# A change to a kernel

A Trainium2 kernel in raw Bass. Each change is traced through the code before it is run; then its result is given, and at the end why.

## The inputs

From the reference program:

~~~python
D_MODEL = 1024
BATCH = 1
SEQ = 1024
DEPTH = 2
GRID_W = 64
HEAD_DIM = D_MODEL // 16
GROUP_W = 4 * HEAD_DIM
MIX_WIDTH = 4 * GROUP_W
N_HEADS_A = 4
N_KV_A = 2
GQA_GROUP = N_HEADS_A // N_KV_A
N_HEADS_B = 4
MLA_Q_RANK = 3 * HEAD_DIM
MLA_KV_RANK = 2 * HEAD_DIM
MLA_NOPE = HEAD_DIM
MLA_ROPE = HEAD_DIM // 2
MLA_V = HEAD_DIM
N_HEADS_C = 4
DIFF_QK = HEAD_DIM // 2
DIFF_V = HEAD_DIM
N_HEADS_D = 4
NA_ROWS_MAX = 8
NA_COLS = 16
D_FF = 4 * D_MODEL
Q_BLOCK = 128
ROPE_BASE = 10000.0
EPS = 1e-6
A_COLS = (N_HEADS_A + 2 * N_KV_A) * HEAD_DIM
B_COLS = MLA_Q_RANK + MLA_KV_RANK + MLA_ROPE
C_COLS = 3 * GROUP_W
D_COLS = 3 * GROUP_W
IN_COLS = A_COLS + B_COLS + C_COLS + D_COLS
SPLITS = (A_COLS, A_COLS + B_COLS, A_COLS + B_COLS + C_COLS)
kernel_name = 'hybrid_parallel_heads_encoder'
_drawn_inputs = setup_inputs
def setup_inputs(seed: int = 0) -> dict:
    key = jax.random.key(seed)
    ks = jax.random.split(key, 26)
    L = DEPTH
    def dense(k, fan_in, fan_out):
        return jax.random.normal(k, (L, fan_in, fan_out), jnp.float32) * fan_in ** -0.5
    def gain(k, dim):
        return 1.0 + 0.02 * jax.random.normal(k, (L, dim), jnp.float32)
    def small(k, shape, sc):
        return sc * jax.random.normal(k, shape, jnp.float32)
    return {
        'x': jax.random.normal(ks[0], (BATCH, SEQ, D_MODEL), jnp.float32),
        'norm_mix_pre': gain(ks[1], D_MODEL),
        'norm_mix_post': gain(ks[2], D_MODEL),
        'norm_mlp_pre': gain(ks[3], D_MODEL),
        'norm_mlp_post': gain(ks[4], D_MODEL),
        'w_in': dense(ks[5], D_MODEL, IN_COLS),
        'a_q_norm': gain(ks[6], HEAD_DIM),
        'a_k_norm': gain(ks[7], HEAD_DIM),
        'b_cq_norm': gain(ks[8], MLA_Q_RANK),
        'b_ckv_norm': gain(ks[9], MLA_KV_RANK),
        'b_w_uq': dense(ks[10], MLA_Q_RANK, N_HEADS_B * (MLA_NOPE + MLA_ROPE)),
        'b_w_ukv': dense(ks[11], MLA_KV_RANK, N_HEADS_B * (MLA_NOPE + MLA_V)),
        'c_lambda_q1': small(ks[12], (L, DIFF_QK), 0.1),
        'c_lambda_k1': small(ks[13], (L, DIFF_QK), 0.1),
        'c_lambda_q2': small(ks[14], (L, DIFF_QK), 0.1),
        'c_lambda_k2': small(ks[15], (L, DIFF_QK), 0.1),
        'd_rel_bias': small(ks[16], (L, N_HEADS_D, 2 * NA_ROWS_MAX - 1, 2 * NA_COLS - 1), 0.1),
        'g_out_a': gain(ks[17], GROUP_W),
        'g_out_b': gain(ks[18], GROUP_W),
        'g_out_c': gain(ks[19], DIFF_V),
        'g_out_d': gain(ks[20], GROUP_W),
        'w_out': dense(ks[21], MIX_WIDTH, D_MODEL),
        'w_up': dense(ks[22], D_MODEL, D_FF),
        'w_down': dense(ks[23], D_FF, D_MODEL),
    }
def setup_inputs(seed=0):
    import zlib
    import numpy as np
    out = dict(_drawn_inputs(seed))
    spreads = {}
    factors = {'norm_mix_post': 2.98,
     'norm_mlp_pre': 3.546,
     'norm_mlp_post': 3.646,
     'a_q_norm': 7.639,
     'a_k_norm': 7.103,
     'b_cq_norm': 8.0,
     'b_ckv_norm': 3.879,
     'c_lambda_q2': 3.657,
     'c_lambda_k2': 2.975,
     'g_out_a': 5.992,
     'g_out_b': 6.314,
     'g_out_c': 8.0,
     'g_out_d': 6.119}
    for name, (base, spread) in spreads.items():
        noise = np.random.default_rng([zlib.crc32(name.encode()), seed]).standard_normal(out[name].shape)
        drawn = base * np.exp(spread * noise) if base else spread * noise
        out[name] = __import__('jax').numpy.asarray(drawn.astype(out[name].dtype))
    for name, factor in factors.items():
        out[name] = (out[name] * factor).astype(out[name].dtype)
    return out
~~~

## The kernel

This version passes the check below. Parts that the changes do not touch are left out, as marked.

~~~python
from contextlib import ExitStack
import itertools
import math
import numpy as np
import concourse.bass as bass
from concourse import mybir
ALU = mybir.AluOpType
ACT = mybir.ActivationFunctionType
AX_X = mybir.AxisListType.X
F32 = mybir.dt.float32
F32R = mybir.dt.float32r
P = 128
SEQ, D, DEPTH = 1024, 1024, 2
NT = SEQ // P
KT = D // P
HALF = 512
HD = 64
GRID_W = 64
NHEAD = 4
B_Q, B_KV, B_ROPE = 3 * HD, 2 * HD, HD // 2
# ... lines 21 to 25 left out
NA_R, NA_C = 8, 16
REL_C = 2 * NA_C - 1
REL_R = 2 * NA_R - 1
# ... lines 29 to 32 left out
REL_PAD = 256
REL_ROW = REL_N + 2 * REL_PAD
GRID_H = SEQ // GRID_W
STRIP = P // GRID_H
# ... lines 37 to 95 left out
def build(nc, a, out):
    with ExitStack() as ctx:
        S = Sems(ctx, nc)
# ... lines 99 to 112 left out
        h_hi = sb(ctx, "h_hi", [P, KT, SEQ], F32R)
# ... lines 114 to 165 left out
        def front_stage(w, vec, wa_h, wa_l, opening):
            TURN_LAG, VALUE_LAG = 2, 4
            N_ALL = NHEAD * NT
# ... lines 169 to 171 left out
            with ExitStack() as c, nc.Block() as block:
# ... lines 173 to 192 left out
                nmax = cm.take("nmax_c", [P, 2 * N_ALL])
                z = cm.take("z_c", [P, 2, N_ALL])
                rz = cm.take("rz_c", [P, 2, N_ALL])
                weight = cm.take("weight_c", [P, N_ALL])
# ... lines 197 to 206 left out
                vt = arena((80, 88)).take("v_out", [P, 2, 2 * NHEAD, P], F32R)
                a_raw = [arena(span).take(f"a_row_raw{j}", [P, A_FIRST // 2, HALF]) for j, span in enumerate(((28, 34), (36, 42)))]
                u_ps = ps(c, "u_ps_p", [P, 4, HALF])
                t_ps = ps(c, "t_ps_p", [P, 4, HALF])
# ... lines 211 to 220 left out
                def x_turned(t):
                    return pair_of_banks(t_ps, 2 * (t % 2))
                def unit_out(u):
                    return pair_of_banks(u_ps, 2 * u) if u < 2 else pair_of_banks(t_ps, 0)
                def unit_scale(u):
                    return 1.0 if u % 2 else c_scale[:, u // 2:u // 2 + 1] if u < 4 else -HD ** -0.5
                def s_ps(r):
                    return pair_of_banks(u_ps, 2 * r)
# ... lines 229 to 235 stand in the diff
                    return (slice(None), n // 2 % 2, slice(b * NT // 2, (b + 1) * NT // 2),
                            slice(n % 2 * P, (n % 2 + 1) * P))
# ... lines 238 to 253 stand in the diff
                    return a_raw[r // 3][:, r % 3, :]
                @block.sync
                def _(sp):
# ... lines 257 to 275 left out
                    def spill_fill(i):
                        sp.wait_ge(S["fill_lo"], i + 1)
                        spill_half(LEAD + i // 2, i % 2)
# ... lines 279 to 362 left out
                    spill_fill(0)
                    unit(6)
                    spill_fill(1)
                    spill_fill(2)
# ... lines 367 to 382 stand in the diff
                        sp.wait_ge(S[f"spilled{j}"], 32 * UNITS)
                    for j in range(2):
                        sp.wait_ge(S[f"c_spilled{j}"], 16 * NHEAD // 2)
# ... lines 386 to 435 left out
                def _(pe):
# ... lines 437 to 469 left out
                    for i in range(4 if opening else 2, NT):
                        if i >= 4:
                            pe.wait_ge(S["row_taken"], i - 3)
                        for k in range(KT):
                            row_product(i, k)
                    for u in range(LEAD):
                        pe.wait_ge(S["w_lo"], u + 1)
                        if u < 2:
                            pe.wait_ge(S["row_taken"], NT - 2 + 2 * u)
                        for k in range(KT):
                            last = part_products(unit_out(u), u_h[u % 3][:, k, :], u_l[u % 3][:, k, :], h_hi[:, k, :],
                                                 h_lo[:, k, :], k == 0, k == KT - 1)
                        last.then_inc(S["gemm_done"], 1)
                    def fill(i, lo, hi):
# ... lines 484 to 491 stand in the diff
                            last = nc.tensor.matmul(fill_ps(i), wt[u % 3][:, k, :], x_[:, k, half(i)], start=(at == 0),
                                                    stop=(at == 3 * KT - 1))
                        if hi == 3 * KT:
                            last.then_inc(S["fill_done"], 1)
                    def scores(n, r):
# ... lines 497 to 499 left out
                        else:
                            pe.wait_ge(S["exp_done"], 2 * n + r - 1)
                        if t == 0 and r == 0:
                            pe.wait_ge(S[f"head_landed{h % 2}"], 16 * 9 * (h // 2 + 1))
                        for at in (0, HALF):
                            last = nc.tensor.matmul(s_ps(r)[:, at:at + HALF], ops[h % 2]["q_s"][:, r, tokens(t)],
                                                    ops[h % 2]["k_s"][:, r, at:at + HALF], start=True, stop=True)
                        last.then_inc(S["scores_done"], 1)
                    def turn(n, b):
# ... lines 509 to 514 left out
                        transposes(pe, t_ps[:, b, :], lambda k: first[:, n % 3, (4 * b + k) * P:(4 * b + k + 1) * P], 4) \
                            .then_inc(S["ptr_done"], 1)
                    def values(g, part):
                        if part == 0:
                            pe.wait_ge(S["pt_lo"], 4 * g + 4)
                            if g == 0:
                                pe.wait_ge(S["fill_lo"], 2)
# ... lines 522 to 555 left out
                def _(act):
                    def row_high(r):
# ... lines 558 to 561 left out
                        nc.scalar.activation(wv_h[:, r, :], row_source(r), ACT.Copy).then_inc(S["row_hi"], 1)
                    def a_row_high(r):
# ... lines 564 to 568 left out
                        nc.scalar.activation(wa_h[:, r, :], a_source(r), ACT.Copy).then_inc(S["row_hi"], 1)
# ... lines 570 to 576 left out
                    def unit_weight_high(u):
# ... lines 578 to 582 left out
                        nc.scalar.activation(u_h[u % 3][:, :, :], u_raw[:, :, :], ACT.Copy).then_inc(S["w_hi"], 1)
                    def unit_high(u):
# ... lines 585 to 593 left out
                        nc.scalar.activation(st_h[:, :], unit_out(u), ACT.Copy, scale=unit_scale(u)).then_inc(S["hi_done"], 1)
                    def fill_high(i):
                        u = LEAD + i // 2
                        act.wait_ge(S["fill_done"], i + 1)
                        act.wait_ge(S[f"spilled{i % 2}"], 32 * u)
                        nc.scalar.activation(st_h[:, half(i)], fill_ps(i), ACT.Copy, scale=unit_scale(u)) \
                            .then_inc(S["fill_hi"], 1)
# ... lines 601 to 608 left out
                    def h_high(t):
                        act.wait_ge(S["x_turned"], t + 1)
                        nc.scalar.activation(h_hi[:, :, tokens(t)], by_feature(x_turned(t)),
                                             ACT.Copy).then_inc(S["h_hi_done"], 1)
# ... lines 613 to 633 left out
                    def exponential(n, r):
# ... lines 635 to 641 left out
                        nc.scalar.activation(dst, s_ps(r), ACT.Exp, scale=-1.0, bias=nmax[:, e:e + 1],
                                             accum_out=z[:, r, n:n + 1]).then_inc(S["exp_done"], 1)
                    def scale_sum(n):
                        if n == 0:
                            act.wait_ge(S["lam_done"], 1)
                        act.wait_ge(S["exp_done"], 2 * n + 1)
                        nc.scalar.activation(weight[:, n:n + 1], z[:, 0, n:n + 1], ACT.Copy, scale=lam) \
                            .then_inc(S["lam_scaled"], 1)
                    def high(n, b):
# ... lines 651 to 653 left out
                        nc.scalar.activation(pt_h[place(n, b)], turned(b), ACT.Copy).then_inc(S["pt_hi"], 1)
                    def lift(g):
# ... lines 656 to 658 left out
                        nc.scalar.activation(ot[:, :], ot_ps, ACT.Copy).then_inc(S["ot_done"], 1)
# ... lines 660 to 674 left out
                    unit_high(0)
                    unit_weight_high(3)
                    unit_high(1)
# ... lines 678 to 690 stand in the diff
                            exponential(n + 1, 0)
                        if 0 <= n - TURN_LAG < N_ALL:
                            high(n - TURN_LAG, 1)
                        if n + 1 < N_ALL:
# ... lines 695 to 701 left out
                        if n == N_ALL + 1:
                            a_row_high(0)
                        if n == N_ALL + 2:
# ... lines 705 to 707 left out
                def _(dve):
# ... lines 709 to 713 left out
                    def value_low(t):
                        dve.wait_ge(S["v_hi"], t + 1)
                        nc.vector.tensor_tensor(vt[:, t % 2, :, HD:P], u_ps[:, t % 4, :].rearrange("p (h d) -> p h d", d=HD),
                                                vt[:, t % 2, :, 0:HD], ALU.subtract).then_inc(S["v_lo"], 1)
                        dve.wait_ge(S["v_lo"], t + 1)
                        dve.sem_inc(S["row_taken"], 1)
# ... lines 720 to 724 left out
                    def unit_low(u):
                        dve.wait_ge(S["hi_done"], u + 1)
                        low_part(st_l[:, :], unit_out(u), st_h[:, :], u).then_inc(S["lo_done"], 1)
                    def fill_low(i):
                        dve.wait_ge(S["fill_hi"], i + 1)
                        low_part(st_l[:, half(i)], fill_ps(i), st_h[:, half(i)], LEAD + i // 2).then_inc(S["fill_lo"], 1)
# ... lines 731 to 765 left out
                    def weigh(n):
                        dve.wait_ge(S["exp_done"], 2 * n + 2)
# ... lines 768 to 790 left out
                    dve.wait_ge(S["lam_exp"], 1)
                    after(nc.vector.tensor_tensor(lam, ls[:, 1:2], ls[:, 0:1], ALU.subtract))
                    after(nc.vector.tensor_tensor(lam, lam, li[:, 0:1], ALU.subtract))
# ... lines 794 to 807 stand in the diff
                            maximum(n + 1, 1)
                        s = n - VALUE_LAG
                        if s >= 1 and s % 2 == 0:
                            divide(s // 2 - 1)
                        if 0 <= n - TURN_LAG < N_ALL:
# ... lines 813 to 815 left out
        def rows_stage(w, vec, wq, wkv, A, B, w1_h, w1_l):
# ... lines 817 to 820 left out
            with ExitStack() as c, nc.Block() as block:
                bw = arena((64, 80))
                bw_h = bw.take("bh_w_h", [P, 3, NHEAD, P], F32R)
                bw_l = bw.take("bh_w_l", [P, 3, NHEAD, P], F32R)
# ... lines 825 to 831 left out
                at = arena((104, 128))
                gc_q = at.take("cos_q", [P, NT, HD])
                gs_q = at.take("sin_q", [P, NT, HD])
                gc_k = at.take("cos_k", [P, NT, HD])
                gs_k = at.take("sin_k", [P, NT, HD])
                sq = at.take("a_sq", [P, 2, 6 * HD])
                xn = at.take("a_xn", [P, 6, HD])
                t1 = at.take("a_t1", [P, 6, HD])
                t2 = at.take("a_t2", [P, 6, HD])
                res = at.take("a_res", [P, 2, 6, 2, HD])
                g_a = at.take("a_gain", [P, 2, HD])
                ss = at.take("a_ss", [P, 2, 6])
                row_raw = arena((128, 132)).take("w_row_raw", [P, 2, HALF])
                bw_raw = arena((128, 134)).take("bh_w_raw", [P, 3, NHEAD, P])
# ... lines 846 to 864 left out
                u_ps = ps(c, "u_ps_p", [P, 4, HALF])
                t_ps = ps(c, "t_ps_p", [P, 2, SEQ])
# ... lines 867 to 872 left out
                    return r // KT, r % KT
                def row_source(q):
# ... lines 875 to 880 stand in the diff
                    return unit_out(g).rearrange("p (t e d) -> p t e d", t=4, e=NHEAD)
                @block.sync
                def _(sp):
# ... lines 884 to 902 left out
                    for k, rows in enumerate(w_rows[0:2]):
                        q_rows = wq[k * P:k * P + rows]
                        nope = bw_raw[0:rows, k, 0:2, :].rearrange("p u (h d) -> p (u h) d", h=2)
                        rope = bw_raw[0:rows, k, 2, :].rearrange("p (e d) -> p e d", e=NHEAD)
                        swap = bw_raw[0:rows, k, 3, :].rearrange("p (e d) -> p e d", e=NHEAD)
# ... lines 908 to 934 left out
                    sp.wait_ge(S["stack_landed"], 16 * (2 + 2 * NHEAD))
# ... lines 936 to 953 left out
                def _(pe):
                    def row_product(i, k):
                        hi, lo = row_dst[i // NT]
                        n = row_width[i // NT]
                        for x, wt in ((h_hi, hi), (h_hi, lo), (h_lo, hi)):
                            last = nc.tensor.matmul(u_ps[:, i % 4, 0:n], x[:, k, tokens(i)], wt[:, k, :],
                                                    start=(k == 0 and x is h_hi and wt is hi),
                                                    stop=(k == KT - 1 and x is h_lo))
                        if k == KT - 1:
                            last.then_inc(S["row_done"], 1)
                    def turn_back(j):
                        if j >= 2:
                            pe.wait_ge(S["back_lo"], j - 1)
                        if j < NT:
                            pe.wait_ge(S["res_done"], j + 1)
                            transposes(pe, t_ps[:, j % 2, :], lambda h: res[:, j % 2, h].rearrange("p a d -> p (a d)"), 6) \
                                .then_inc(S["back_done"], 1)
                        else:
                            pe.wait_ge(S["b_res"], j - NT + 1)
                            transposes(pe, t_ps[:, j % 2, :], lambda k: xb[:, j % 2, k * P:(k + 1) * P], 3) \
                                .then_inc(S["back_done"], 1)
# ... lines 975 to 979 left out
                    for i in range(2, 2 * NT):
                        if i == NT:
                            pe.wait_ge(S["row_lo"], N_ROWS)
                        if i >= 4:
                            pe.wait_ge(S["row_taken"], i - 3)
                        for k in range(KT):
                            row_product(i, k)
                        turn_back(i - 2)
                    def unit_half(j):
                        o, tok = u_ps[:, j, :], slice(j * HALF, (j + 1) * HALF)
                        for k in range(KT):
                            for wt, x in ((u_h, h_hi), (u_h, h_lo), (u_l, h_hi)):
                                last = nc.tensor.matmul(o, wt[:, k, :], x[:, k, tok], start=(k == 0 and x is h_hi and wt is u_h),
                                                        stop=(k == KT - 1 and wt is u_l))
                        return last
                    pe.wait_ge(S["w_lo"], 1)
# ... lines 996 to 1003 stand in the diff
                            last = part_products(dst, bw_h[0:rows, k, j, :], bw_l[0:rows, k, j, :],
                                                 b_h[0:rows, k, :], b_l[0:rows, k, :], k == 0, k == 1)
                        return last
                    def key_unit(j, dst):
                        return part_products(dst, bw_h[:, 2, j, :], bw_l[:, 2, j, :], b_h[:, 2, :], b_l[:, 2, :], True, True)
                    def value_tiles(g, dst):
                        wv_h, wv_l = (x[:, 2, 2:4, :].rearrange("p u d -> p (u d)") for x in (bw_h, bw_l))
                        for i in range(4):
                            out_cols = dst[:, i * 2 * P:(i + 1) * 2 * P]
                            for x, wt in ((b_h, wv_h), (b_h, wv_l), (b_l, wv_h)):
                                last = nc.tensor.matmul(out_cols, x[:, 2, tokens(4 * g + i)], wt,
                                                        start=(x is b_h and wt is wv_h), stop=(x is b_l))
# ... lines 1016 to 1033 stand in the diff
                        part, k = row_of(q)
                        act.wait_ge(S[f"row_landed{q % 2}"], 16 * (q // 2 + 1))
                        nc.scalar.activation(row_dst[part][0][:, k, :], row_source(q), ACT.Copy).then_inc(S["row_hi"], 1)
                    def a_square(t):
# ... lines 1038 to 1040 left out
                        nc.scalar.activation(sq[:, t % 2, :], u_ps[:, t % 4, 0:6 * HD], ACT.Square) \
                            .then_inc(S["square_done"], 1)
                        nc.scalar.activation(A["v_s"][:, :, t, 0:HD],
                                             u_ps[:, t % 4, 6 * HD:NA].rearrange("p (k d) -> p k d", k=2), ACT.Copy) \
# ... lines 1045 to 1048 left out
                    def back_high(j):
                        act.wait_ge(S["back_done"], j + 1)
                        if j < NT:
                            nc.scalar.activation(A["q_h"][:, :, tokens(j)],
                                                 t_ps[:, j % 2, 0:HALF].rearrange("p (h n) -> p h n", h=4),
                                                 ACT.Copy, scale=HD ** -0.5)
                            nc.scalar.activation(A["k_s"][:, :, tokens(j)],
                                                 t_ps[:, j % 2, HALF:6 * P].rearrange("p (h n) -> p h n", h=2),
                                                 ACT.Copy).then_inc(S["back_hi"], 1)
                        else:
                            nc.scalar.activation(b_h[:, :, tokens(j)],
                                                 t_ps[:, j % 2, 0:3 * P].rearrange("p (h n) -> p h n", h=3),
                                                 ACT.Copy).then_inc(S["back_hi"], 1)
                    def b_square(t):
                        act.wait_ge(S["row_done"], NT + t + 1)
                        x = u_ps[:, t % 4, :]
# ... lines 1065 to 1070 left out
                    def b_weights_high():
                        act.wait_ge(S["copy_landed"], 16 * 10)
                        for k, rows in enumerate(w_rows):
                            nc.scalar.activation(bw_h[0:rows, k, :, :], bw_raw[0:rows, k, :, :], ACT.Copy) \
                                .then_inc(S["bw_hi"], 1)
                    def rope_high():
                        act.wait_ge(S["rope_done"], 1)
                        nc.scalar.activation(rope_h[:, :], roped[:, :], ACT.Copy).then_inc(S["rope_hi"], 1)
                    def query_high(e):
                        act.wait_ge(S["q_gemm"], e // 2 + 1)
                        nc.scalar.activation(B["q_h"][0:HD, e, :], t_ps[e % 2 * HD:(e % 2 + 1) * HD, e // 2, :], ACT.Copy,
# ... lines 1082 to 1088 stand in the diff
                        nc.scalar.activation(head_values(g)[:, :, :, 0:HD], value_products(g), ACT.Copy) \
                            .then_inc(S["tt_hi"], 1)
                    row_high(0)
# ... lines 1092 to 1101 left out
                    for t in range(NT):
# ... lines 1103 to 1105 left out
                            b_weights_high()
                        if t == 3:
                            act.wait_ge(S["w_landed"], 16)
# ... lines 1109 to 1114 stand in the diff
                    head_values_high(1)
# ... lines 1116 to 1123 stand in the diff
                    def after(ins):
                        step[0] += 1
                        ins.then_inc(S["dve_step"], 1)
# ... lines 1127 to 1141 left out
                    def a_sums(t):
                        dve.wait_ge(S["square_done"], t + 1)
                        if t >= 2:
                            dve.wait_ge(S["row_taken"], t - 1)
                        nc.vector.tensor_reduce(ss[:, t % 2, :], sq[:, t % 2, :].rearrange("p (h d) -> p h d", d=HD),
                                                AX_X, ALU.add).then_inc(S["sum_done"], 1)
                    def a_norm(t):
                        dve.wait_ge(S["a_v_hi"], t + 1)
                        nc.vector.tensor_tensor(A["v_s"][:, :, t, HD:P],
                                                u_ps[:, t % 4, 6 * HD:NA].rearrange("p (k d) -> p k d", k=2),
# ... lines 1152 to 1154 left out
                        nc.vector.tensor_tensor(xn[:, :, :], u_ps[:, t % 4, 0:6 * HD].rearrange("p (h d) -> p h d", d=HD),
                                                ss[:, t % 2, :].unsqueeze(2).to_broadcast([P, 6, HD]), ALU.mult) \
                            .then_inc(S["row_taken"], 1)
                        dve.wait_ge(S["row_taken"], t + 1)
# ... lines 1159 to 1174 left out
                    def back_low(j):
                        dve.wait_ge(S["back_hi"], j + 1)
                        if j < NT:
                            nc.vector.scalar_tensor_tensor(out=A["q_l"][:, :, tokens(j)],
                                                           in0=t_ps[:, j % 2, 0:HALF].rearrange("p (h n) -> p h n", h=4),
                                                           scalar=HD ** -0.5, in1=A["q_h"][:, :, tokens(j)],
                                                           op0=ALU.mult, op1=ALU.subtract)
                            nc.vector.tensor_tensor(A["k_s"][HD:P, :, tokens(j)],
                                                    t_ps[HD:P, j % 2, HALF:6 * P].rearrange("p (h n) -> p h n", h=2),
                                                    A["k_s"][HD:P, :, tokens(j)], ALU.subtract).then_inc(S["back_lo"], 1)
                        else:
                            nc.vector.tensor_tensor(b_l[:, :, tokens(j)],
                                                    t_ps[:, j % 2, 0:3 * P].rearrange("p (h n) -> p h n", h=3),
                                                    b_h[:, :, tokens(j)], ALU.subtract).then_inc(S["back_lo"], 1)
                    def b_norm(t):
                        x = u_ps[:, t % 4, :]
                        k0 = B_Q + B_KV
# ... lines 1192 to 1197 left out
                        nc.vector.scalar_tensor_tensor(out=xb[:, t % 2, 2 * P:3 * P], in0=x[:, B_Q:k0],
                                                       scalar=b_st[:, 1, t:t + 1], in1=g_b[:, B_Q:k0],
                                                       op0=ALU.mult, op1=ALU.mult)
                        counted(nc.vector.tensor_tensor(b_t1[:, :], x[:, k0:k0 + B_ROPE], cos_b[:, t, :], ALU.mult))
                        counted(nc.vector.tensor_tensor(b_t2[:, 0:half], x[:, k0 + half:k0 + B_ROPE], sin_b[:, t, 0:half],
                                                        ALU.mult))
                        counted(nc.vector.tensor_tensor(b_t2[:, half:B_ROPE], x[:, k0:k0 + half],
                                                        sin_b[:, t, half:B_ROPE], ALU.mult))
                        dve.wait_ge(S["dve_step"], step[0])
                        dve.sem_inc(S["row_taken"], 1)
                        nc.vector.tensor_tensor(xb[:, t % 2, B_Q:B_Q + B_ROPE], b_t1[:, :], b_t2[:, :], ALU.add) \
# ... lines 1209 to 1215 stand in the diff
                                                             in1=cs[:, 1, :], op0=ALU.mult, op1=ALU.mult))
                        nc.vector.tensor_tensor(roped[:, :], roped[:, :], t_ps[:, 1, :], ALU.add) \
                            .then_inc(S["rope_done"], 1)
# ... lines 1219 to 1222 left out
                    def query_low(e):
                        dve.wait_ge(S["q_hi"], e + 1)
                        nc.vector.scalar_tensor_tensor(out=B["q_l"][0:HD, e, :],
                                                       in0=t_ps[e % 2 * HD:(e % 2 + 1) * HD, e // 2, :], scalar=QK ** -0.5,
                                                       in1=B["q_h"][0:HD, e, :], op0=ALU.mult, op1=ALU.subtract) \
# ... lines 1228 to 1234 stand in the diff
                        nc.vector.tensor_tensor(head_values(g)[:, :, :, HD:P], value_products(g),
                                                head_values(g)[:, :, :, 0:HD], ALU.subtract).then_inc(S["tt_lo"], 1)
                    tables()
# ... lines 1238 to 1243 left out
                    dve.wait_ge(S["gain_landed"], 16 * 4)
                    for t in range(NT):
                        b_norm(t)
# ... lines 1247 to 1252 stand in the diff
                    head_values_low(0)
                    rope_low()
# ... lines 1255 to 1262 stand in the diff
            n_groups = n_all // 2
            kmax = max(t[1] for t in tiles)
            base_of = [min(tiles[i][0], tiles[i + 1][0]) for i in range(0, NT, 2)]
# ... lines 1266 to 1273 left out
            with ExitStack() as c, nc.Block() as block:
# ... lines 1275 to 1281 left out
                t_ps = ps(c, f"t_ps_{tag}", [P, 2, HALF])
                ot_ps = ps(c, f"ot_ps_{tag}", [P, HALF])
                o_ps = ps(c, f"o_ps_{tag}", [P, NT, HD])
                if fetch is not None:
# ... lines 1286 to 1289 left out
                def _(pool):
                    clear_last(pool)
                    if pool_work is not None:
# ... lines 1293 to 1304 left out
                def _(pe):
                    def scores(n):
                        m, i = seq(n)
                        first, cnt = tiles[i][0:2]
                        if n >= 2:
                            pe.wait_ge(S["exp_done"], n - 1)
# ... lines 1311 to 1318 left out
                    def turn(n):
                        m, i = seq(n)
                        pe.wait_ge(S["exp_done"], n + 1)
# ... lines 1322 to 1367 left out
                def _(act):
                    def split(n):
# ... lines 1370 to 1374 left out
                        for p, k0, k1 in pieces(n):
                            act.wait_ge(S["ptr_done"], p + 1)
                            nc.scalar.activation(pt_h[:, g % 2, off + k0:off + k1, j * P:(j + 1) * P],
                                                 turned(p, k0, k1),
                                                 ACT.Copy).then_inc(S["pt_hi"], 1)
# ... lines 1380 to 1385 left out
                    def exponential(n):
# ... lines 1387 to 1390 left out
                        nc.scalar.activation(prob[:, n % 2, 0:cnt * P], s_ps[:, n % 2, 0:cnt * P], ACT.Exp,
                                             scale=1.0 if tiles[n % NT][2] is None else -1.0, bias=nmax[:, n:n + 1], accum_out=z[:, n:n + 1]) \
                            .then_inc(S["exp_done"], 1)
# ... lines 1394 to 1402 left out
                def _(dve):
# ... lines 1404 to 1420 left out
                    def split(n):
# ... lines 1422 to 1424 left out
                        for p, k0, k1 in pieces(n):
                            dve.wait_ge(S["pt_hi"], p + 1)
                            at = (slice(None), g % 2, slice(off + k0, off + k1), slice(j * P, (j + 1) * P))
# ... lines 1428 to 1446 left out
        def window_stage(mem, maps, tiles, mix_cols, mix, fetch, values_landed):
# ... lines 1448 to 1459 left out
            with ExitStack() as c, nc.Block() as block:
# ... lines 1461 to 1467 left out
                t_ps = ps(c, "t_ps_d", [P, 2, HALF])
# ... lines 1469 to 1484 left out
                def _(pe):
                    def scores(n):
                        m, i = n // NT, n % NT
                        first, cnt = tiles[i][0:2]
                        if n >= DEEP:
                            pe.wait_ge(S["exp_done"], n - DEEP + 1)
# ... lines 1491 to 1495 left out
                    def turn(n):
                        pe.wait_ge(S["exp_done"], n + 1)
# ... lines 1498 to 1541 left out
                def _(act):
                    def exponential(n):
# ... lines 1544 to 1547 left out
                        nc.scalar.activation(prob[:, n % DEEP, 0:cnt * P], s_ps[:, n % DEEP, 0:cnt * P], ACT.Exp,
                                             scale=-1.0, bias=nmax[:, n:n + 1], accum_out=z[:, n:n + 1]) \
                            .then_inc(S["exp_done"], 1)
                    def high(n):
# ... lines 1552 to 1555 left out
                        nc.scalar.activation(pt_h[place(n)], turned(n), ACT.Copy).then_inc(S["pt_hi"], 1)
# ... lines 1557 to 1607 left out
        for layer in range(DEPTH):
# ... lines 1609 to 1616 left out
            B = {"q_h": h_hi[:, 0:NHEAD, :], "k_h": h_hi[:, NHEAD:2 * NHEAD, :],
# ... lines 1618 to 1696 left out
            def fetch_biases(sp):
# ... lines 1698 to 1700 left out
                for h in range(NHEAD):
                    for s in range(3):
                        at = REL_PAD + h * REL_R * REL_C + (NA_R - 1) * REL_C + NA_C - 1 + (s - 1) * STRIP
# ... lines 1704 to 1707 left out
            def fetch_ab(sp):
# ... lines 1709 to 1713 left out
                sp.wait_ge(S["c_landed"], 16 * NHEAD)
            def mask_bias(pool):
                pool.wait_ge(S["const_landed"], 16)
                pool.wait_ge(S["bias_landed"], 16 * 3 * NHEAD)
# ... lines 1718 to 1770 left out
            with ExitStack() as c, nc.Block() as block:
# ... lines 1772 to 1819 left out
                def _(pe):
                    def turn_mix(t):
                        pe.wait_ge(S["norm_done"], t + 1)
                        if t >= 1:
                            pe.wait_ge(S["tt_lo"], t)
# ... lines 1825 to 1843 left out
                    pe.wait_ge(S["tt_lo"], 1)
# ... lines 1845 to 1853 left out
                    for t in range(1, NT):
                        pe.wait_ge(S["tt_lo"], t + 1)
# ... lines 1856 to 1866 left out
                def _(act):
# ... lines 1868 to 1874 left out
                    def mix_high(t):
                        act.wait_ge(S["tt_done"], t + 1)
                        nc.scalar.activation(h_hi[:, :, t * P:(t + 1) * P], by_feature(m_ps),
                                             ACT.Copy).then_inc(S["tt_hi"], 1)
# ... lines 1879 to 1895 left out
                    def high(s):
                        ks = slice(0, KT) if s < NT // 2 else HIGH
                        act.wait_ge(S["tr_done"], s + 1)
                        nc.scalar.activation(h_f[:, ks, s * P:(s + 1) * P], by_feature(h_ps)[:, ks, :],
                                             ACT.Copy).then_inc(S["hi_done"], 1)
# ... lines 1901 to 1927 left out
                def _(dve):
# ... lines 1929 to 1955 left out
                    def mix_low(t):
                        dve.wait_ge(S["tt_hi"], t + 1)
                        nc.vector.tensor_tensor(h_lo[:, :, t * P:(t + 1) * P], by_feature(m_ps),
                                                h_hi[:, :, t * P:(t + 1) * P], ALU.subtract) \
                            .then_inc(S["tt_lo"], 1)
# ... lines 1961 to 2028 left out
            with ExitStack() as c, nc.Block() as block:
                RING = 8
                NG = NPAIR // 2
                N_ALL = 7 * NG
# ... lines 2033 to 2106 left out
                def _(sp):
# ... lines 2108 to 2128 left out
                    def residual(t):
# ... lines 2130 to 2133 left out
                        if t == HT + 2:
                            sp.wait_ge(S["d_lo"], N_ALL - 2)
# ... lines 2136 to 2168 left out
                    sp.wait_ge(S["d_lo"], N_ALL)
# ... lines 2170 to 2252 left out
                def _(act):
                    def tok_block_high(j):
                        src, _, ks, tok = tok_blocks[j]
                        nc.scalar.activation(hc_h[:, j], src[:, ks, tok], ACT.Copy).then_inc(S["hc_hi"], 1)
                    def weight_high(x):
# ... lines 2258 to 2264 left out
                        nc.scalar.activation(w_h[:, x % RING], weight_block(x), ACT.Copy).then_inc(S["w_hi"], 1)
                    def copy_product(m, j, dst, sem):
# ... lines 2267 to 2269 left out
                        nc.scalar.activation(dst, bank(m, bank_of[j]), ACT.Copy).then_inc(S[sem], 1)
# ... lines 2271 to 2275 left out
                    def high(n):
# ... lines 2277 to 2281 left out
                        nc.scalar.activation(g_h[:, n % 4], dn_raw[:, n % 3], ACT.Copy).then_inc(S["d_hi"], 1)
# ... lines 2283 to 2343 left out
                    def tok_high(s):
# ... lines 2345 to 2347 left out
                        nc.scalar.activation(h_hi[:, :, s * P:(s + 1) * P], by_feature(turned(s)),
                                             ACT.Copy).then_inc(S["hi_done"], 1)
# ... lines 2350 to 2586 left out
~~~

## The check

Each version is built for the chip and then run in the instruction-level simulator with its race detector on. The run must end, and the outputs must be finite and agree with the reference within bounds. A version can fail by a data race, a semaphore race, a deadlock, NaN or inf, wrong values, a read of memory that it has not written, or a refusal by the build. The simulator fills memory that was never written with NaN and refuses most reads of bytes that still belong to an earlier tile.

## Change 1, to the kernel above

~~~diff
--- before.py
+++ after.py
@@ -229,7 +229,8 @@
                 ot_ps = t_ps[:, 2, 0:2 * P]
                 o_ps = t_ps[:, 2, 2 * P:2 * P + 2 * HD].rearrange("p (t d) -> p t d", t=2)
                 def fill_ps(i):
-                    return t_ps[:, 2 if i == 1 else 3, :]
+                    return t_ps[:, 2, :] if i == 1 else u_ps[:, i - 6, :] if i >= 6 else t_ps[:, 3, :]
+                FILL_AFTER = {2: 1, 3: 3, 4: 4, 5: 5}
                 def turned(b):
                     return t_ps[:, b, :].rearrange("p (k n) -> p k n", k=NT // 2)
                 def place(n, b):
@@ -238,16 +239,15 @@
                 def half(i):
                     return slice(i % 2 * HALF, (i % 2 + 1) * HALF)
                 def fill_part(n):
-                    if n < 2:
-                        return 2, 12 * n, 12 * n + 12
-                    if 4 <= n < 28 and (n - 4) % 6 < 5:
-                        at = (n - 4) % 6
-                        return (n - 4) // 6 + 3, 5 * at, min(5 * at + 5, 3 * KT)
-                    if n in (32, 33):
-                        return 7, 12 * (n - 32), 12 * (n - 31)
+                    if n in (0, 33, 34):
+                        return 2 if n == 0 else n - 27, 0, 3 * KT
+                    if n in (2, 3, 31, 32):
+                        at = 12 * (n % 2) if n < 4 else 12 * (n - 31)
+                        return 3 if n < 4 else 5, at, at + 12
+                    if 6 <= n < 30 and n % 2 == 0:
+                        return 4, n - 6, n - 4
                     return None
-                def fill_taken(n):
-                    return n if n in (1, 2) else (n - 9) // 6 + 3 if 4 <= n < 28 and n % 6 == 3 else 7 if n == 34 else None
+                FILLS_TAKEN = {1: (1, 2), 4: (3,), 29: (4,), 33: (5,), 34: (6,), 35: (7,)}
                 def row_source(r):
                     return rows_first[:, r, :] if r < ROWS_FIRST else v_raw[:, r % 2, :]
                 def a_source(r):
@@ -367,16 +367,16 @@
                     spill_fill(3)
                     load_head(2)
                     spill_mix(0)
-                    spill_fill(4)
                     load_head(3)
                     spill_mix(1)
-                    spill_fill(5)
-                    spill_fill(6)
                     spill_mix(2)
+                    spill_fill(4)
                     sp.wait_ge(S["max_done"], 2 * N_ALL)
                     sp.wait_ge(S["fill_done"], 4)
                     for r in range(A_FIRST):
                         sp.dma_start(a_source(r), w[r * P:(r + 1) * P, A0:A0 + 8 * HD]).then_inc(S[f"a_row_landed{r // 2}"], 16)
+                    spill_fill(5)
+                    spill_fill(6)
                     spill_fill(7)
                     spill_mix(3)
                     for j in range(2):
@@ -484,8 +484,10 @@
                         u = LEAD + i // 2
                         if lo == 0:
                             pe.wait_ge(S["w_lo"], u + 1)
-                            if i >= 2:
-                                pe.wait_ge(S["fill_lo"], 1 if i == 2 else i)
+                            if i in FILL_AFTER:
+                                pe.wait_ge(S["fill_lo"], FILL_AFTER[i])
+                            if i >= 6:
+                                pe.wait_ge(S["exp_done"], 2 * N_ALL)
                         for at in range(lo, hi):
                             k, j = at // 3, at % 3
                             wt, x_ = ((u_h, h_hi), (u_h, h_lo), (u_l, h_hi))[j]
@@ -678,13 +680,13 @@
                     unit_weight_high(4)
                     unit_high(2)
                     unit_weight_high(5)
+                    fill_high(0)
                     exponential(0, 0)
                     exponential(0, 1)
                     scale_sum(0)
-                    fill_high(0)
                     for n in range(N_ALL + VALUE_LAG):
-                        if fill_taken(n) is not None:
-                            fill_high(fill_taken(n))
+                        for i in FILLS_TAKEN.get(n, ()):
+                            fill_high(i)
                         if 0 <= n - TURN_LAG < N_ALL:
                             high(n - TURN_LAG, 0)
                         if n + 1 < N_ALL:
@@ -794,14 +796,14 @@
                     dve.sem_inc(S["lam_done"], 1)
                     for u in range(LEAD):
                         unit_low(u)
+                    fill_low(0)
                     maximum(0, 0)
                     maximum(0, 1)
-                    fill_low(0)
                     for n in range(N_ALL + VALUE_LAG + 1):
                         if n + 1 < N_ALL:
                             maximum(n + 1, 0)
-                        if fill_taken(n) is not None:
-                            fill_low(fill_taken(n))
+                        for i in FILLS_TAKEN.get(n, ()):
+                            fill_low(i)
                         if n < N_ALL:
                             weigh(n)
                         if n + 1 < N_ALL:
@@ -875,6 +877,8 @@
                     return row_raw[:, q % 2, 0:row_width[row_of(q)[0]]]
                 def unit_out(u):
                     return u_ps[:, 2 * (u % 2):2 * (u % 2) + 2, :].rearrange("p a n -> p (a n)")
+                def key_bank(j):
+                    return unit_out(1) if j == 0 else t_ps[:, 0, :]
                 def head_values(g):
                     return B["v_s"][:, :, 4 * g:4 * g + 4, :].rearrange("p e t d -> p t e d")
                 def value_products(g):
@@ -996,8 +1000,8 @@
                     pe.wait_ge(S["row_taken"], 2 * NT - 2)
                     unit_half(0)
                     turn_back(2 * NT - 2)
+                    turn_back(2 * NT - 1)
                     unit_half(1).then_inc(S["unit_done"], 1)
-                    turn_back(2 * NT - 1)
                     def query_unit(j, dst):
                         for k in range(2):
                             rows = w_rows[k]
@@ -1016,18 +1020,18 @@
                         return last
                     pe.wait_ge(S["bw_lo"], 3)
                     pe.wait_ge(S["back_lo"], 2 * NT)
-                    query_unit(2, t_ps[:, 0, :])
+                    pe.wait_ge(S["row_taken"], 2 * NT)
+                    for j in range(2):
+                        key_unit(j, key_bank(j)).then_inc(S["kv_gemm"], 1)
                     query_unit(3, t_ps[:, 1, :]).then_inc(S["rope_gemm"], 1)
-                    pe.wait_ge(S["row_taken"], 2 * NT)
+                    pe.wait_ge(S["k_lo"], NHEAD)
+                    query_unit(2, t_ps[:, 0, :]).then_inc(S["rope_gemm"], 1)
                     pe.wait_ge(S["unit_lo"], 1)
                     for g in range(2):
                         value_tiles(g, unit_out(g)).then_inc(S["tt_done"], 1)
                     pe.wait_ge(S["rope_done"], 1)
                     for j in range(2):
                         query_unit(j, t_ps[:, j, :]).then_inc(S["q_gemm"], 1)
-                    for j in range(2):
-                        pe.wait_ge(S["tt_lo"], j + 1)
-                        key_unit(j, unit_out(j)).then_inc(S["kv_gemm"], 1)
                 @block.scalar
                 def _(act):
                     def row_high(q):
@@ -1082,7 +1086,7 @@
                                              scale=QK ** -0.5).then_inc(S["q_hi"], 1)
                     def key_high(e):
                         act.wait_ge(S["kv_gemm"], e // 2 + 1)
-                        nc.scalar.activation(B["k_h"][0:HD, e, :], unit_out(e // 2)[e % 2 * HD:(e % 2 + 1) * HD], ACT.Copy) \
+                        nc.scalar.activation(B["k_h"][0:HD, e, :], key_bank(e // 2)[e % 2 * HD:(e % 2 + 1) * HD], ACT.Copy) \
                             .then_inc(S["k_hi"], 1)
                     def head_values_high(g):
                         act.wait_ge(S["tt_done"], g + 1)
@@ -1109,6 +1113,8 @@
                             nc.scalar.activation(u_h[:, :, :], u_raw[:, :, :], ACT.Copy).then_inc(S["w_hi"], 1)
                     back_high(2 * NT - 2)
                     back_high(2 * NT - 1)
+                    for e in range(NHEAD):
+                        key_high(e)
                     act.wait_ge(S["unit_done"], 1)
                     nc.scalar.activation(st_h[:, :], unit_out(0), ACT.Copy).then_inc(S["unit_hi"], 1)
                     head_values_high(0)
@@ -1116,8 +1122,6 @@
                     rope_high()
                     for e in range(NHEAD):
                         query_high(e)
-                    for e in range(NHEAD):
-                        key_high(e)
                 @block.vector
                 def _(dve):
                     step = [0]
@@ -1209,7 +1213,7 @@
                             .then_inc(S["b_res"], 1)
                     def rope():
                         dve.wait_ge(S["table_landed"], 16 * 2 * NHEAD)
-                        dve.wait_ge(S["rope_gemm"], 1)
+                        dve.wait_ge(S["rope_gemm"], 2)
                         counted(nc.vector.scalar_tensor_tensor(out=roped[:, :], in0=t_ps[:, 0, :], scalar=QK ** -0.5,
                                                                in1=cs[:, 0, :], op0=ALU.mult, op1=ALU.mult))
                         after(nc.vector.scalar_tensor_tensor(out=t_ps[:, 1, :], in0=t_ps[:, 1, :], scalar=QK ** -0.5,
@@ -1228,7 +1232,7 @@
                             .then_inc(S["q_lo"], 1)
                     def key_low(e):
                         dve.wait_ge(S["k_hi"], e + 1)
-                        nc.vector.tensor_tensor(B["k_l"][0:HD, e, :], unit_out(e // 2)[e % 2 * HD:(e % 2 + 1) * HD],
+                        nc.vector.tensor_tensor(B["k_l"][0:HD, e, :], key_bank(e // 2)[e % 2 * HD:(e % 2 + 1) * HD],
                                                 B["k_h"][0:HD, e, :], ALU.subtract).then_inc(S["k_lo"], 1)
                     def head_values_low(g):
                         dve.wait_ge(S["tt_hi"], g + 1)
@@ -1247,6 +1251,8 @@
                         back_low(NT + t - 2)
                     back_low(2 * NT - 2)
                     back_low(2 * NT - 1)
+                    for e in range(NHEAD):
+                        key_low(e)
                     dve.wait_ge(S["unit_hi"], 1)
                     nc.vector.tensor_tensor(st_l[:, :], unit_out(0), st_h[:, :], ALU.subtract).then_inc(S["unit_lo"], 1)
                     rope()
@@ -1255,8 +1261,6 @@
                     head_values_low(1)
                     for e in range(NHEAD):
                         query_low(e)
-                    for e in range(NHEAD):
-                        key_low(e)
             end_stage()
         def attention_stage(tag, mem, prob_mem, maps, tiles, mix_cols, mix, fetch=None, values_landed=0, pool_work=None):
             n_all = len(maps) * NT
~~~

### Trace

1. Diff by hunk.
   - `fill_ps`: fills 6 and 7 move to `u_ps` banks 0 and 1. `FILL_AFTER` is new. `fill_part` and `FILLS_TAKEN` are a new schedule.
   - SP: `spill_fill(4)` moves after `spill_mix(2)`. `spill_fill(5)` and `spill_fill(6)` move after the A-row loads.
   - PE `fill`: new `fill_lo` counts, and an `exp_done` wait for i >= 6.
   - ACT and DVE: fill 0 is taken before the first exponentials and maxima.
   - Rows stage: `key_bank` is added and `turn_back(15)` precedes `unit_half(1)`. Key products come first, then `query_unit(3)`, a `k_lo` wait and `query_unit(2)`. `rope` waits for 2. The `tt_lo` waits go.

2. Does the schedule cover each fill? With 3*KT = 24:
   - n=0 gives (2,0,24).
   - n=2 gives (3,0,12) and n=3 gives (3,12,24).
   - n=6 gives (4,0,2), n=16 gives (4,10,12) and n=28 gives (4,22,24).
   - n=31 gives (5,0,12) and n=32 gives (5,12,24).
   - n=33 and n=34 give fills 6 and 7 whole.
   Every fill starts at `at == 0` and ends at 23, so start, stop and `fill_done` occur once each. The PE loop's bounds are left out. ACT runs n to 35 and DVE to 36, so key 35 is reached on both.

3. Bank 3 reuse. Fills 0, 2, 3, 4 and 5 share it. Fill 2 waits `fill_lo` 1 (fill 0 evacuated), fill 3 waits 3, fill 4 waits 4 and fill 5 waits 5. Each value is the count after the previous owner's low part. Fill 1 is in bank 2, which also holds `ot_ps` and `o_ps`; `values` at g == 0 waits `fill_lo` 2. The bank is free by then.

4. Banks `u_ps` 0 and 1 for fills 6 and 7. These held scores with r=0. PE waits `exp_done >= 2*N_ALL` = 64, which is every exponential. Each exponential takes `nmax` as bias, so the matching maximum has already read the scores. The last scores are n=31, before the fills at n=33 and n=34. Fills 6 and 7 use different banks, so neither needs to wait for the other.

5. Can the front stage deadlock early?
   - `fill_high(0)` needs `fill_done` 1 and `spilled0` >= 96, that is, units 0..2 spilled. DVE has run `unit_low(0..2)` before `fill_low(0)`. The PE pre-loop and early SP lines are left out; nothing printed makes them depend on an exponential.
   - ACT n=1 takes fills 1 and 2. Fill 2 needs PE n=0, with `fill_lo` 1 supplied before the DVE loop, and `spilled0` >= 128 from `spill_fill(0)`.
   - DVE n=1 first does `maximum(2,0)`, whose scores wait `exp_done` 3. That count comes from ACT n=0.
   - PE n=2 then gets `fill_lo` 3. Fill 3 is taken at n=4 and needs `spilled1` 128 from `spill_fill(1)`, which needs `fill_lo` 2. No cycle appears.

6. The late part.
   - Fill 4 finishes at PE n=28 and is taken at 29. It needs `spilled0` 160 from `spill_fill(2)`.
   - Fill 5 starts at PE n=31 with `fill_lo` 5 and is taken at 33. It needs `spilled1` 160 from `spill_fill(3)`.
   - Fill 6 at ACT n=34 needs `spilled0` 192 from `spill_fill(4)`. SP gets there after `spill_mix(2)`. Head 2 ends with group 11, whose `divide(11)` is at DVE n=28.
   - Fill 7 at n=35 needs `spilled1` 192 from `spill_fill(5)`, behind the row loads; those wait for `max_done` 64 and `fill_done` 4, both long met, and `fill_lo` 6 comes from DVE n=33.
   - `a_row_high(0)` at n=33 needs loads that SP issues after `fill_lo` 5. It completes.

7. What did the moved spills guard? Before, the loads into `a_raw` (KiB 28 to 34 and 36 to 42) followed `spill_fill(6)`, hence `fill_lo` 7. Now they follow only `fill_lo` 5, plus `max_done` 64 and `fill_done` 4. Could `a_raw` overlap weights of unit 5 (slot 2) or unit 6 (slot 0), read by fills 5 to 7? The explicit `fill_done` 4 matches the release of unit 4's slot 1. The addresses of `u_h`, `u_l` and `ops` are left out, so this stays open, as do the waits inside `a_row_high` on `wa_h`. No printed line shows an overlap.

8. Rows stage, the head of the tail. PE waits `row_taken` 14, and `unit_half(0)` and `unit_half(1)` write banks 0 and 1, last used by rows 12 and 13. `turn_back(15)` waits `back_lo` 14 and `b_res` 8; neither depends on `unit_done`. ACT and DVE do their `back` 15 work before the unit, so the swap creates no circular wait.

9. Key products. `key_unit(0)` writes `unit_out(1)`, banks 2 and 3, last used by rows 14 and 15; `row_taken` 16 covers them. `key_unit(1)` writes `t_ps[:, 0, :]`, last `turn_back(14)`, covered by `back_lo` 16. Its operands `b_h`, `b_l`, `bw_h` and `bw_l` are covered by `back_lo` 16 and `bw_lo` 3.

10. `key_high` writes `B["k_h"]`, which is `h_hi[:, NHEAD:2 * NHEAD, :]`. `unit_half(1)` reads every feature of `h_hi`, tokens from 512. Could the write overtake that read? ACT waits `kv_gemm`, raised by a matmul issued after `unit_half(1)`. The Trainium skill's TensorE page states that matmuls start and complete in program order, so the increment implies the reads finished. If `k_l` lies in `h_lo` (its line is left out), the same chain through `k_hi` protects it.

11. Later banks. `query_unit(3)` writes `t_ps[:, 1, :]`, freed by `back_lo` 16. `query_unit(2)` overwrites key bank 1 after `k_lo` 4. `value_tiles(0)` needs `unit_lo` 1 for banks 0 and 1. `value_tiles(1)` uses banks 2 and 3, whose key products were released by the same `k_lo` 4. `rope` waits `rope_gemm` 2, so both inputs exist; query units 0 and 1 wait `rope_done`.

12. Order across engines in the tail. ACT: back, `key_high` 0..3, `unit_done`, `st_h`, values. DVE: back, `key_low` 0..3, `unit_hi`, `unit_lo`, `rope`. PE: `unit_done`, keys, query 3, `k_lo` 4, query 2, `unit_lo`. Every wait points backwards. The removed `tt_lo` waits guarded key products over the value banks; nothing writes those banks after the values now.

13. Values. `key_bank(e // 2)` is used by both high and low and matches PE: heads 0 and 1 in `unit_out(1)`, heads 2 and 3 in `t_ps[:, 0, :]`. The partition slices start at 0 or 64. The arithmetic is unchanged.

14. Weighing. No printed line yields a fault. The riskiest printed access is `key_high` over `h_hi`, closed by `kv_gemm` on a later matmul. The remaining doubt is a data race of the earlier `a_raw` loads with weights of later fills, resting on unseen addresses. The forecast is a pass.

Verdict before the run: it passes the check (chance of passing: 76 in 100).

### Result

The version passed the check. It also gave the right result on a Trainium2 chip.

## Why change 1 passed

A near version failed with a data race:

~~~text
RaceCondition: Single-core race (core 0)
WRITE(h_hi) without proper synchronization with prior op READ(h_hi) which is PE instruction #1771, but this WRITE is only synchronized with PE instructions through #1759.
Prior Instruction I-3876 :  PE Matmult out=[dt.float32@u_ps_p2_set+512:[[2048, 128], [1, 512]]] in=[dt.float32r@h_hi_set+4608:[[8192, 128], [1, 512]], dt.float32r@w_l7_3216_set+512:[[1024, 128], [1, 128]]] start_tensor_calc=False stop_tensor_calc=False tile_size=(128, 128) tile_position=(0, 0) 
[cut]
~~~

From that version to this one:

~~~diff
--- before.py
+++ after.py
@@ -990,7 +990,7 @@
                             row_product(i, k)
                         turn_back(i - 2)
-                    def unit_half(j, k0, k1):
+                    def unit_half(j):
                         o, tok = u_ps[:, j, :], slice(j * HALF, (j + 1) * HALF)
-                        for k in range(k0, k1):
+                        for k in range(KT):
                             for wt, x in ((u_h, h_hi), (u_h, h_lo), (u_l, h_hi)):
                                 last = nc.tensor.matmul(o, wt[:, k, :], x[:, k, tok], start=(k == 0 and x is h_hi and wt is u_h),
@@ -999,8 +999,8 @@
                     pe.wait_ge(S["w_lo"], 1)
                     pe.wait_ge(S["row_taken"], 2 * NT - 2)
-                    unit_half(0, 0, KT)
+                    unit_half(0)
                     turn_back(2 * NT - 2)
                     turn_back(2 * NT - 1)
-                    unit_half(1, 0, 3)
+                    unit_half(1).then_inc(S["unit_done"], 1)
                     def query_unit(j, dst):
                         for k in range(2):
@@ -1024,5 +1024,4 @@
                     for j in range(2):
                         key_unit(j, key_bank(j)).then_inc(S["kv_gemm"], 1)
-                    unit_half(1, 3, KT).then_inc(S["unit_done"], 1)
                     query_unit(3, t_ps[:, 1, :]).then_inc(S["rope_gemm"], 1)
                     pe.wait_ge(S["k_lo"], NHEAD)
~~~

The place most easily broken is the moved key products. `B["k_h"]` is `h_hi[:, NHEAD:2 * NHEAD, :]`, so `key_high` overwrites features of `h_hi` that `unit_half(1)` reads as its moving operand. ACT's own wait there is `act.wait_ge(S["kv_gemm"], e // 2 + 1)`. In this version `unit_half(1).then_inc(S["unit_done"], 1)` stands before the key products. The TensorE page states that matmuls start and complete in program order, so a key product's `kv_gemm` increment also implies that those reads ended.

The near version left `unit_half(1, 3, KT)` after the key products. Its message names PE instruction #1771, writing `u_ps` at +512 (bank 1, the second half) and reading `h_hi` at +4608 = 4 * 1024 + 512, which is k = 4, tokens from 512. The write to `h_hi` was ordered only through PE #1759. The writer is not named; it is likely `key_high(0)`, whose target is feature 4. Moving the whole product ahead of `kv_gemm` puts the read inside what the wait covers. The rule, a write must be synchronized with every earlier read of the same bytes by another engine, comes from the message; the aliasing comes from the code.

The trace in hindsight. The forecast was right. Step 10 decided it: it named the alias, `key_high` over `h_hi`, and closed it with `kv_gemm` on a matmul issued after `unit_half(1)`, which is the order the near version lacked. One detail of step 1 is false: it speaks of new `fill_lo` counts in PE `fill`, but for fills 2 to 5 `FILL_AFTER` gives the same counts 1, 3, 4 and 5 as the old line; only fills 6 and 7 lose theirs, in favour of the `exp_done` wait. The forecast does not rest on it. Step 7 rested on left-out lines: the addresses of `u_h`, `u_l` and `ops` against `a_raw`, now loaded after `fill_lo` 5 instead of 7. The pass shows the race detector found no unordered overlap there. Steps 2, 5, 6 and 10 also touched left-out lines (the PE loop's bounds, early PE and SP lines, the inside of `spill_mix`, the place of `k_l`); the completed run settles that none of them deadlocks or races in the simulator, and the chip run gave the right result.

To carry over. When a product is moved ahead of others and its result is stored over an operand buffer, check that every matmul reading that buffer is issued before the increment the storing engine waits on, including the later part of a split product.
